# A change to a kernel

A Trainium2 kernel in Tile. Each change is traced through the code before it is run; then its result is given, and at the end why.

## The inputs

From the reference program:

~~~python
D_MODEL = 1024
BATCH = 1
SEQ = 256
DEPTH = 1
GRID_W = 64
CTX_LEN = 256
HG_DIM = 128
HG_WIDTH = D_MODEL // 2
HG_HEADS = HG_WIDTH // HG_DIM
MLP_WIDTH = D_MODEL - HG_WIDTH
MLP_HEADS = 4
MLP_DIM = MLP_WIDTH // MLP_HEADS
MLP_CHUNK = 128
SCAN_CHUNK = 32
MIX_WIDTH = HG_WIDTH + MLP_WIDTH
PROJ_WIDTH = 5 * HG_WIDTH + 2 * MLP_WIDTH
D_FF = 2816
CONV_W = 3
EPS = 1e-6
PLE_DIM = 256
BRANCH_WIDTH = D_MODEL // 2
N_BRANCH = 3
FOX_HEAD_DIM = 64
FOX_HEADS = BRANCH_WIDTH // FOX_HEAD_DIM
FOX_WIDTH = FOX_HEADS * FOX_HEAD_DIM
FOX_BLOCK = 128
SC_WIDTH = BRANCH_WIDTH
SC_KERNEL = 3
DN_HEAD_DIM = 128
DN_HEADS = BRANCH_WIDTH // DN_HEAD_DIM
DN_WIDTH = DN_HEADS * DN_HEAD_DIM
DN_CONV = 4
DN_CHUNK = 64
D_FF_2 = 128 * ((8 * D_MODEL // 3 + 127) // 128)
FFN_CONV = 3
IN_SIZES = (3 * FOX_WIDTH, FOX_HEADS, 3 * SC_WIDTH, 3 * DN_WIDTH, DN_HEADS, DN_HEADS, DN_WIDTH, N_BRANCH * D_MODEL)
IN_WIDTH = sum(IN_SIZES)
_drawn_inputs = setup_inputs
def setup_inputs(seed=0):
    out = dict(first_inputs(seed))
    for name, value in second_inputs(seed + 1).items():
        if name != "x":
            out[name + "_2"] = value
    return out
def setup_inputs(seed=0):
    import zlib
    import numpy as np
    out = dict(_drawn_inputs(seed))
    spreads = {}
    factors = {'ctx': 8.0,
     'c_ctx': 8.0,
     'hg_norm': 2.909,
     'sgu_norm_g': 2.85,
     'sgu_norm_b': 8.0,
     'b_spatial': 2.812,
     'conv_b': 8.0,
     'g_mix_2': 2.927,
     'fox_q_gain_2': 132.15,
     'fox_k_gain_2': 200.0,
     'dn_norm_gain_2': 34.179,
     'g_ffn_2': 14.934,
     'g_ple_2': 200.0,
     'w_ple_gate_2': 24.336,
     'p_2': 8.0,
     'b_fox_f_2': 6.396,
     'w_ple_2': 8.0}
    for name, (base, spread) in spreads.items():
        noise = np.random.default_rng([zlib.crc32(name.encode()), seed]).standard_normal(out[name].shape)
        drawn = base * np.exp(spread * noise) if base else spread * noise
        out[name] = __import__('jax').numpy.asarray(drawn.astype(out[name].dtype))
    for name, factor in factors.items():
        out[name] = (out[name] * factor).astype(out[name].dtype)
    return out
~~~

## The kernel

This version passes the check below. Parts that the changes do not touch are left out, as marked.

~~~python
from itertools import chain
import numpy as np
import concourse.bass as bass
from concourse import mybir
F32 = mybir.dt.float32
F32R = mybir.dt.float32r
I32 = mybir.dt.int32
AF = mybir.ActivationFunctionType
ALU = mybir.AluOpType
AX = mybir.AxisListType
PSUM = bass.MemoryType.PSUM
EPS = 1e-6
NEG = -(2.0 ** 127)
HD = 128 ** -0.5
def view(a, dims):
    return bass.AP(a.tensor, a.offset, [list(a.ap[0])] + [list(d) for d in dims])
def bcol(a, n):
    return view(a, [[0, n]])
VEC = {}
_n = 0
for _name, _w in (
    ("c", 8), ("c_ctx", 8), ("norm_mix", 8), ("b_ada", 48), ("norm_ffn", 8), ("hg_norm", 4),
    ("conv_b", 22), ("conv_w", 198), ("norm_final", 8), ("g_mix", 8), ("g_ffn", 8), ("g_ple", 8),
    ("fox_q", 1), ("fox_k", 1), ("dn_gain", 1), ("sc_conv", 12), ("dn_conv", 48), ("ffn_conv", 132),
):
    VEC[_name] = _n
    _n += _w
# ... lines 28 to 51 stand in the diff
        for _ in g:
            pass
def interleave(main, fill, ratio=1.0):
    owed = 0.0
    alive = True
    for _ in main:
        owed += ratio
        while alive and owed >= 1.0:
            owed -= 1.0
            alive = next(fill, StopIteration) is not StopIteration
    for _ in fill:
        pass
class Net:
    def __init__(self, tc, A, out, dbg=None):
        self.tc, self.nc, self.A, self.out, self.dbg = tc, tc.nc, A, out, dbg or {}
    def dump(self, name, ap):
        if name in self.dbg:
            self.nc.sync.dma_start(self.dbg[name], ap)
    def plan_weights(self):
# ... lines 71 to 82 stand in the diff
        for j in range(4):
            add(("out1", j), A["w_out1"][j])
        for j in range(22):
            add(("up1", j), A["w_up1"][j])
        for j in range(11):
            add(("down1", j), A["w_down1"][j])
        for j in range(20):
            if j == 4:
                add(("in2s", 0), A["w_in2s"][0])
            add(("in2", j), A["w_in2"][j])
        for t in range(2):
            for half in range(2):
                for j in range(2):
                    add(("in2", 20 + 4 * t + 2 * half + j), A["w_in2"][20 + 4 * t + 2 * half + j])
                add(("br2", 2 * t + half), A["w_br2"][2 * t + half])
        for j in range(28, 32):
            add(("in2", j), A["w_in2"][j])
        for j in (4, 5):
            add(("br2", j), A["w_br2"][j])
        for j in range(4):
            add(("o2", j), A["w_o2"][j])
        for j in range(22):
            add(("up2", j), A["w_up2"][j])
        for j in range(11):
            add(("down2", j), A["w_down2"][j])
        add(("ple", 0), A["w_ple"][0])
        for j in range(4):
            add(("pg", j), A["w_pg"][j])
        self.plan = plan
        self.loaded, self.ready, self.used = 0, 0, 0
        self.raw, self.split = {}, {}
        self.by_pool = {("up1", j) for j in range(22)}
        self.also = {}
        self.place = {}
    def _load(self):
        key, ap, _ = self.plan[self.loaded]
        n = ap.shape[1]
        t = self.place.pop(key)() if key in self.place else self.wraw.tile([128, n], F32, tag="raw", name="raw")
        self.nc.sync.dma_start(t[:], ap)
        self.raw[key] = t
        self.loaded += 1
        for dst, src in self.also.pop(key, ()):
            self.nc.sync.dma_start(dst, src)
    def _split(self):
# ... lines 127 to 130 left out
        if sp:
            raw = self.raw.pop(key)
            parts = []
            if key[0] == "in2s":
                both = self.whi.tile([128, 8, 2, 16], F32R, tag="hi", name="both")
                src = raw[:].rearrange("p (k c) -> p k c", k=8)
                self.hilo(both[:, :, 0], both[:, :, 1], src)
                parts, n = both[:].rearrange("p k a c -> p k (a c)"), 0
# ... lines 139 to 142 left out
                hi = whi.tile([128, c.stop - at], F32R, tag="hi", name="hi")
# ... lines 144 to 150 left out
    def weights(self, key, look=1):
        assert self.plan[self.used][0] == key, (self.plan[self.used][0], key)
        self.used += 1
        while self.ready < min(self.used + look, len(self.plan)):
            self._split()
        while self.loaded < min(self.used + (10 if self.used < 8 else 4), len(self.plan)):
            self._load()
        return self.split.pop(key) if self.plan[self.used - 1][2] else self.raw.pop(key)
    def mm3(self, ps, wh, wl, xh, xl, start, stop):
        mm = self.nc.tensor.matmul
        mm(ps, wh, xh, start=start, stop=False)
        mm(ps, wl, xh, start=False, stop=False)
        mm(ps, wh, xl, start=False, stop=stop)
    @staticmethod
    def block(parts, i):
        c = slice(i % 8 * 128, i % 8 * 128 + 128)
        return [t[:, c] for t in parts[i // 8]]
# ... lines 168 to 172 left out
    def product(self, ps, parts, b0, K, xh, xl, tok=slice(0, 256)):
        for k in range(K):
            wh, wl = self.block(parts, b0 + k)
            self.mm3(ps, wh, wl, xh[:, k, tok], xl[:, k, tok], k == 0, k == K - 1)
    def panel(self, key, xh, xl, look=1):
        parts = self.weights(key, look)
        ps = self.pm.tile([128, 2, 256], F32, tag="mm", name="ps")
        for m in range(2):
            self.product(ps[:, m], parts, 8 * m, 8, xh, xl)
        return ps
    def pair(self, i, cols=256):
        return [self.hp.tile([128, 8, cols], F32R, tag=f"h{i}{p}", name=f"h{i}{p}") for p in "hl"]
# ... lines 185 to 187 left out
    def two_wide(self, keys, xh, xl, n, mid):
        parts = [self.weights(key, 2 - i) for i, key in enumerate(keys)]
        ps = [[self.pm.tile([128, n], F32, tag="mm", name="psw") for _ in range(2)] for _ in keys]
        for k in range(4):
            for p, t in zip(parts, ps):
                for m in range(2):
                    wh, wl = self.block(p, 8 * m + k)
                    self.mm3(t[m][:], wh, wl, xh[:, k], xl[:, k], k == 0, False)
        mid()
        for p, t in zip(parts, ps):
            for m in range(2):
                for k in range(4, 8):
                    wh, wl = self.block(p, 8 * m + k)
                    self.mm3(t[m][:], wh, wl, xh[:, k], xl[:, k], False, k == 7)
        return ps
    def two_panels(self, keys, xh, xl, mid=None):
        parts = [self.weights(key, 2 - i) for i, key in enumerate(keys)]
        ps = [self.pm.tile([128, 2, 256], F32, tag="mm", name="ps") for _ in keys]
        for k in range(4):
            for p, t in zip(parts, ps):
                for m in range(2):
                    wh, wl = self.block(p, 8 * m + k)
                    self.mm3(t[:, m], wh, wl, xh[:, k], xl[:, k], k == 0 and m == 0, False)
        if mid is not None:
            mid()
        for p, t in zip(parts, ps):
            for m in range(2):
                for k in range(4, 8):
                    wh, wl = self.block(p, 8 * m + k)
                    self.mm3(t[:, m], wh, wl, xh[:, k], xl[:, k], False, k == 7 and m == 1)
        return ps
    def panels(self, name, n, xh, xl):
        first = self.two_panels([(name, 0), (name, 1)], xh, xl)
        for j in range(n):
            yield j, first[j] if j < 2 else self.panel((name, j), xh, xl)
    def tokens(self, parts, xh, xl, b):
        ps = self.pm.tile([128, 256], F32, tag="mm", name="psv")
        t = slice(b * 128, b * 128 + 128)
        for k in range(8):
            wh, wl = self.rows_of(parts, k, 256)
            self.mm3(ps[:], xh[:, k, t], xl[:, k, t], wh, wl, k == 0, k == 7)
        return ps
    def rsqrt(self, r, x, n):
        nc = self.nc
        c = r.shape[1]
        v, t = (self.small.tile([128, c], F32, tag=t, name=t) for t in ("rv", "rt"))
# ... lines 234 to 242 left out
    def table(self, func, after):
        t = self.small.tile([128, 1], F32, tag="tbl", name="tbl")
        self.nc.scalar.activation(t[:], after, func, bias=self.eps[:], scale=0.0)
    def token_sums(self, acc):
        st = self.pc.tile([128, 2], F32, tag="ch", name="st")
        for b in range(2):
            self.nc.tensor.matmul(st[:, b : b + 1], acc[:, b * 128 : b * 128 + 128], self.ones[:, 0:1], start=True, stop=True)
        return st
    def rstd(self, acc, n):
        r = self.small.tile([128, 2], F32, tag="rstd", name="r")
        self.rsqrt(r[:], self.token_sums(acc)[:], n)
        return r
    def factor(self, acc, func=None):
        r = self.rstd(acc, 1024)
        if func is not None:
            self.table(func, r[:, 0:1])
        return self.keep(self.spread(r))
    def keep(self, ps):
        t = self.small.tile([128, 256], F32, tag="bcs", name="bcs", bufs=1)
        self.nc.scalar.copy(t[:], ps[:])
        return t
    def spread(self, cols):
        nc = self.nc
        dg = self.small.tile([128, 256], F32, tag="diag", name="dg", bufs=1)
        for b in range(2):
            nc.vector.tensor_scalar(dg[:, b * 128 : b * 128 + 128], self.eye, cols[:, b : b + 1], None, ALU.mult)
        ps = self.pc.tile([128, 256], F32, tag="ch", name="bc")
        nc.tensor.matmul(ps[:], self.ones, dg[:], start=True, stop=True)
        return ps
    def square_add(self, acc, x, first, gain=1.0):
        nc = self.nc
        if first:
            nc.scalar.activation(acc, x, AF.Square, scale=gain)
        else:
            sq = self.small.tile([128, 256], F32, tag="sq", name="sq")
            nc.scalar.activation(sq[:], x, AF.Square, scale=gain)
            nc.vector.tensor_tensor(acc, acc, sq[:], ALU.add)
# ... lines 280 to 288 stand in the diff
                self.hilo(hh[:, k], hl[:, k], h[:])
            else:
                sh = shift[:, k : k + 1]
                nc.scalar.activation(hh[:, k], h[:], AF.Identity, bias=sh)
                nc.vector.scalar_tensor_tensor(hl[:, k], h[:], sh, hh[:, k].bitcast(F32), ALU.add, ALU.subtract)
    def build(self):
        tc, nc, A = self.tc, self.nc, self.A
        from contextlib import ExitStack
        with ExitStack() as es:
            pool = lambda name, bufs, **kw: es.enter_context(tc.tile_pool(name=name, bufs=bufs, **kw))
            self.cpool = pool("cst", 1)
            self.wraw, self.whi, self.wlo = pool("wraw", 3), pool("whi", 4), pool("wlo", 4)
            self.small = pool("small", 2)
            self.res = pool("res", 2)
            self.hp = pool("h", 1)
            self.extra = None
            self.pm, self.pc = pool("pm", 4, space=PSUM), pool("pc", 4, space=PSUM)
            self.plan_weights()
            vec = self.cpool.tile([128, NV], F32, name="vec")
            nc.scalar.dma_start(vec[:], A["vec"])
            self.V = lambda name, n, at=0: vec[:, VEC[name] + at : VEC[name] + at + n]
# ... lines 310 to 317 stand in the diff
            self.lev = lambda n: cst[:, CST["lev"] + 128 * n : CST["lev"] + 128 * n + 128]
            self.ind = cst[:, CST["ind"] : CST["ind"] + 64]
            self.fold = cst[:, CST["fold"] : CST["fold"] + 16]
            self.eps = self.cpool.tile([128, 1], F32, name="eps")
            nc.vector.memset(self.eps[:], EPS)
            self.rows = self.cpool.tile([128, NR], F32, name="rows")
            self.also["in1", 6] = [(self.rows[:], A["rows"])]
            self.mod = self.cpool.tile([128, 48], F32, name="mod")
# ... lines 326 to 328 left out
            with tc.tile_pool(name="ple", bufs=1) as P, tc.tile_pool(name="plew", bufs=2) as W2:
                p = P.tile([128, 2, 256], F32, name="p")
                nc.scalar.dma_start(p[:].rearrange("p k t -> p (k t)"), A["pT"])
# ... lines 332 to 336 left out
    def mixer1(self, x):
        tc, nc, A, V = self.tc, self.nc, self.A, self.V
        ctxp = tc.tile_pool(name="mix1", bufs=1)
        P = ctxp.__enter__()
        work = tc.tile_pool(name="mix1w", bufs=2)
        W2 = work.__enter__()
        ctx = P.tile([128, 8, 256], F32, tag="ctx", name="ctx")
        self.also["in1", 0] = [(ctx[:].rearrange("p k t -> p (k t)"), A["ctxT"])]
        sgu = P.tile([128, 1024], F32, name="sgu")
# ... lines 346 to 353 stand in the diff
        nc.scalar.activation(cs[:, :, 1], V("c_ctx", 8), AF.Silu)
        def stats(t):
            acc = self.small.tile([128, 256], F32, tag="acc", name="acc")
# ... lines 357 to 362 stand in the diff
                w = self.weights(("ada", 8 * g + k))
                for j in range(4):
                    nc.tensor.matmul(ps[32 * j : 32 * j + 32], cs[:, k], w[:, 512 * j : 512 * j + 512],
                                     start=k == 0, stop=k == 7, tile_position=(0, 32 * j))
                if k < 7:
# ... lines 368 to 407 stand in the diff
                nc.scalar.activation(K[:, d, c], ps[:, 0:256], AF.Sigmoid, scale=-1.0)
                fc = W2.tile([128, 256], F32, tag="fc", name="fc")
                nc.scalar.activation(fc[:], ps[:, 256:512], AF.Sigmoid)
                nc.scalar.activation(Kc[:, d, c], ps[:, 256:512], AF.Sigmoid, scale=-1.0)
                if d == 0:
                    rev = view(fc[:, 255:256], [[-1, 256]])
                    nc.vector.tensor_tensor_scan(rev, rev, rev, 1.0, ALU.mult, ALU.min)
                    nc.vector.tensor_tensor(Kc[:, d, at : at + 255], Kc[:, d, at : at + 255], fc[:, 1:256], ALU.mult)
# ... lines 416 to 424 stand in the diff
            nc.vector.scalar_tensor_tensor(q, ps[:].rearrange("p a b -> p (a b)"), HD,
                                           sg[:].rearrange("p a b -> p (a b)"), ALU.mult, ALU.mult)
        def values(j, dst, blocks, func):
            parts = self.weights(("in1", j))
            half = (j % 2) * 256
            for b in range(blocks):
                ps = self.tokens(parts, hh, hl, b) if b < 2 else self.tokens(parts, hc, lc, b - 2)
                nc.scalar.activation(dst[:, b, half : half + 256], ps[:], func)
        S = P.tile([128, 8, 128], F32, name="S")
        Sx, oT = [], []
        for g in range(2):
            so = P.tile([128, 8, 128], F32, tag=f"f{g}", name="so")
            Sx.append(so[:, 0:4])
            oT.append(so[:, 4:8].rearrange("p (h b) t -> p h (b t)", h=2))
        def gla(g):
            at = g * 512
            f = fs[g]
            q = qt[:, at : at + 512]
            sg = S[:, 4 * g : 4 * g + 4]
            mul = lambda o, a, b: nc.vector.tensor_tensor(o, a, b, ALU.mult)
            ksum = W2.tile([128, 512], F32, tag="w", name="ksum", bufs=5)
            nc.vector.tensor_tensor(ksum[:], K[:, 0, at : at + 512], K[:, 1, at : at + 512], ALU.add)
            ps = self.pc.tile([128, 4, 128], F32, tag="ch", name="pss")
# ... lines 448 to 450 left out
            mul(sg, ps[:], view(self.eye, [[0, 4], [1, 128]]))
            mul(Q[:, 0, at : at + 512], q, f[:, 1])
            mul(Q[:, 1, at : at + 512], q, f[:, 0])
            yield
            tot = [f[:, 0], f[:, 1]]
            for n in range(8):
# ... lines 457 to 459 left out
                nc.scalar.copy(view(kx[:, 0:1], [[2 * B, nb], [B, 2], [1, B]]),
                               view(K[:, 0, at : at + 1], [[2 * B, nb], [1024 + B, 2], [1, B]]))
                ps = self.pc.tile([128, 4, 128], F32, tag="ch", name="pss")
                for i in range(4):
                    if n < 7:
                        qa = view(Q[:, 0, at + 128 * i : at + 128 * i + 1], [[2 * B, 64 // B], [1024 + B, 2], [1, B]])
                    elif i % 2 == 0:
                        qa = Q[:, 1, at + 128 * i + 128 : at + 128 * i + 256]
                    else:
                        qa = Q[:, 0, at + 128 * i - 128 : at + 128 * i]
                    nc.tensor.matmul(ps[:, i], kx[:, i * 128 : i * 128 + 128], qa, start=True, stop=True)
                if n < 7:
                    nc.vector.copy_predicated(sg, view(self.lev(n), [[0, 4], [1, 128]]).bitcast(I32), ps[:])
                else:
                    nc.scalar.copy(Sx[g], ps[:])
                two = lambda a, second: view(a[:, (B if second else 0) : (B if second else 0) + 1], [[2 * B, nb], [1, B]])
                one = lambda a, second: view(a[:, (1 if second else 0) : (1 if second else 0) + 1], [[2, nb], [0, B]])
                qf, qb = Q[:, 1, at : at + 512], Q[:, 0, at : at + 512]
                kf, kb = K[:, 0, at : at + 512], K[:, 1, at : at + 512]
                mul(two(qf, 1), two(qf, 1), one(tot[0], 0))
                mul(two(qb, 0), two(qb, 0), one(tot[1], 1))
                if n < 7:
# ... lines 482 to 484 left out
                    for d in range(2):
                        t = W2.tile([128, nb], F32, tag=f"tot{n}", name="tot")
                        mul(t[:], view(tot[d][:, 0:1], [[2, nb]]), view(tot[d][:, 1:2], [[2, nb]]))
                        new.append(t[:])
# ... lines 489 to 491 left out
        def outputs(g):
            st = self.pc.tile([128, 2, 2], F32, tag="ch", name="ost")
            for h in (2 * g, 2 * g + 1):
                at = h * 256
                sc = W2.tile([128, 2, 256], F32, tag="w", name="sc", bufs=5)
                ps = self.pc.tile([128, 2, 256], F32, tag="ch", name="psc")
                for b in range(2):
                    c = slice(at + b * 128, at + b * 128 + 128)
                    nc.tensor.matmul(ps[:, b], Kc[:, 0, c], Q[:, 1, at : at + 256], start=True, stop=False)
                    nc.tensor.matmul(ps[:, b], Kc[:, 1, c], Q[:, 0, at : at + 256], start=False, stop=True)
                nc.scalar.copy(sc[:], ps[:])
                v = lambda b: vt[:, b, h * 128 : h * 128 + 128]
                po = self.pc.tile([128, 256], F32, tag="ch", name="po")
                nc.tensor.matmul(po[:], v(2), sc[:, 0], start=True, stop=False)
                nc.tensor.matmul(po[:], v(3), sc[:, 1], start=False, stop=False)
                nc.tensor.matmul(po[:, 0:128], v(0), S[:, 2 * h], start=False, stop=False)
                nc.tensor.matmul(po[:, 128:256], v(0), Sx[g][:, 2 * (h % 2)], start=False, stop=False)
                nc.tensor.matmul(po[:, 0:128], v(1), Sx[g][:, 2 * (h % 2) + 1], start=False, stop=False)
                nc.tensor.matmul(po[:, 128:256], v(1), S[:, 2 * h + 1], start=False, stop=True)
                nc.scalar.copy(oT[g][:, h % 2], po[:])
                sq = self.small.tile([128, 256], F32, tag="sq", name="sq")
                nc.scalar.activation(sq[:], po[:], AF.Square)
                for b in range(2):
                    nc.tensor.matmul(st[:, h % 2, b : b + 1], sq[:, b * 128 : b * 128 + 128], self.ones[:, 0:1], start=True, stop=True)
                yield
            self.head_sums[g] = st
        def heads(g):
            st = self.head_sums[g]
            r = self.small.tile([128, 4], F32, tag="rstd4", name="r4")
            self.rsqrt(r[:], st[:].rearrange("p h b -> p (h b)"), 128)
            for i in range(2):
                h = 2 * g + i
                o = oT[g][:, i]
                nc.vector.tensor_tensor(o, o, sz[:, h], ALU.mult)
                bc = self.spread(r[:, 2 * i : 2 * i + 2])
                nc.vector.tensor_tensor(o, o, bc[:], ALU.mult)
                self.hilo(mh[:, 4 + h], ml[:, 4 + h], o)
        sz = P.tile([128, 4, 256], F32, tag="qt", name="sz")
        def zgates(j):
            g = j - 12
            ps = self.panel(("in1", j), hh, hl)
            sg = W2.tile([128, 2, 256], F32, tag="w", name="sg", bufs=5)
            nc.scalar.activation(sg[:], ps[:], AF.Sigmoid)
            for m in range(2):
                nc.vector.scalar_tensor_tensor(sz[:, 2 * g + m], ps[:, m], V("hg_norm", 1, 2 * g + m), sg[:, m], ALU.mult, ALU.mult)
        gv = P.tile([128, 2, 512], F32, name="gv")
        ug = P.tile([128, 4, 256], F32, name="ug")
        def ugates(j):
            ps = self.panel(("in1", j), hh, hl)
            nc.scalar.activation(ug[:, 2 * (j - 10) : 2 * (j - 10) + 2], ps[:], AF.Gelu)
        mh, ml = self.pair(1)
        def spatial():
            for b in range(2):
# ... lines 545 to 560 left out
                ps = self.pc.tile([128, 4, 128], F32, tag="ch", name="psz")
                for h in range(4):
                    nc.tensor.matmul(ps[:, h], y[:, h * 128 : h * 128 + 128], wsp[:, h], start=True, stop=False)
                    nc.tensor.matmul(ps[:, h], self.ones[0:1], bsp[0:1, h * 128 : h * 128 + 128], start=False, stop=True)
# ... lines 565 to 569 left out
        def more(j):
            for _ in range(self.ada_after[j]):
                next(later)
        def fill():
# ... lines 574 to 582 left out
            for j in (12, 13):
                for _ in range(2):
                    next(sp, None)
                zgates(j)
                yield
        def fill0():
            queries(3)
            more(3)
            yield
            for j in (4, 5):
                gates(j)
                more(j)
                yield
            for j in (6, 7):
                values(j, vt, 4, AF.Copy)
                more(j)
                yield
        def main1():
            o = outputs(0)
            for i, _ in enumerate(gla(1)):
                if i % 4 == 1:
                    next(o, None)
# ... lines 605 to 614 stand in the diff
        interleave(gla(0), fill0(), 0.6)
        interleave(main1(), fill(), 0.4)
        for g in range(2):
            heads(g)
        self.dump("mod", self.mod[:, 16:48])
        x1 = self.res.tile([128, 8, 256], F32, tag="x", name="x1")
        acc = self.small.tile([128, 256], F32, tag="acc", name="acc", bufs=2)
        A2 = self.small.tile([128, 8], F32, tag="A2", name="A2", bufs=1)
        nc.vector.scalar_tensor_tensor(A2[:], self.mod[:, 32:40], 1.0, V("norm_ffn", 8), ALU.add, ALU.mult)
        g = self.pair(0, 258)
        sh = view(self.mod[:, 24:25], [[1, 8], [0, 2]])
        nc.scalar.copy(g[0][:, :, 256:258], sh)
        nc.vector.tensor_tensor(g[1][:, :, 256:258], sh, g[0][:, :, 256:258].bitcast(F32), ALU.subtract)
        for j, ps in self.panels("out1", 4, mh, ml):
            for m in range(2):
                i = 2 * j + m
                nc.vector.scalar_tensor_tensor(x1[:, i], ps[:, m], self.mod[:, 16 + i : 17 + i], x[:, i], ALU.mult, ALU.add)
                self.square_add(acc[:], x1[:, i], i == 0)
# ... lines 633 to 635 left out
        self.acc, self.g, self.A2 = acc, g, A2
        self.dump("x1", x1[:])
# ... lines 638 to 640 left out
    def head_norm(self, o, s, hh, hl):
        nc = self.nc
        st = self.pc.tile([4, 256], F32, tag="ch", name="hst")
        for h in range(4):
            sq = self.small.tile([128, 256], F32, tag="sq", name="sq")
            nc.scalar.activation(sq[:], o[h], AF.Square)
            nc.tensor.matmul(st[:], self.ind[:, 15 - h : 19 - h], sq[:], start=h == 0, stop=h == 3)
        r = self.small.tile([4, 256], F32, tag="hrs", name="hrs", bufs=1)
# ... lines 649 to 654 left out
        for h in range(4):
            bc = self.pc.tile([128, 256], F32, tag="ch", name="hbc")
            nc.tensor.matmul(bc[:], bcol(self.pick[:, h : h + 1], 128), self.rr[:], start=True, stop=True)
            t = self.small.tile([128, 256], F32, tag="h", name="h")
            nc.vector.tensor_tensor(t[:], o[h], bc[:], ALU.mult)
            self.hilo(hh[:, h], hl[:, h], t[:])
    def ffn1(self, x1):
        tc, nc, V = self.tc, self.nc, self.V
        x2 = self.res.tile([128, 8, 256], F32, tag="x", name="x2")
        with (tc.tile_pool(name="ffn1", bufs=1) as P, tc.tile_pool(name="ffn1w", bufs=2) as W2,
# ... lines 665 to 668 left out
            def gated(j, a, g, ba=None):
                g = g.rearrange("p (r c) -> p r c", r=4)
                acc = W2.tile([128, 4, 64], F32, tag="cacc", name="cacc")
# ... lines 672 to 690 left out
            hh, hl = self.pair(1)
            bcs = []
# ... lines 693 to 696 left out
            bc = bcs[0]
# ... lines 698 to 710 left out
            acc = [self.small.tile([128, 256], F32, tag="acc", name="acc", bufs=2) for _ in range(2)]
            gain = self.small.tile([128, 8], F32, tag="A2", name="gain2", bufs=1)
# ... lines 713 to 721 left out
        self.acc, self.g, self.gain, self.extra = acc, g, gain, None
        return x2
    def between(self, x2):
        nc, V = self.nc, self.V
# ... lines 726 to 733 left out
        def finish():
            t = self.small.tile([128, 2], F32, tag="rt", name="rt")
            self.rsqrt_of(r[:], v1, t)
            bc = self.spread(r)
# ... lines 738 to 741 left out
    def down(self, key, ah, al):
        parts = None
        for m in range(8):
            ps = self.pm.tile([128, 256], F32, tag="mm", name="psd")
            for k in range(22):
                b = 22 * m + k
                if b % 16 == 0:
                    parts = self.weights((key, b // 16))
                wh, wl = self.block(parts, b % 16)
                self.mm3(ps[:], wh, wl, ah[:, k], al[:, k], k == 0, k == 21)
            yield m, ps
    def mixer2(self, x2):
        tc, nc, A, V = self.tc, self.nc, self.A, self.V
        rows = self.rows
        ctxp = tc.tile_pool(name="mix2", bufs=1)
        P = ctxp.__enter__()
        work = tc.tile_pool(name="mix2w", bufs=2)
        W2 = work.__enter__()
        mul = lambda o, a, b: nc.vector.tensor_tensor(o, a, b, ALU.mult)
        qk_panels = self.panels("in2", 4, *self.g)
        first = next(qk_panels)
        x, both, finish = self.between(x2)
        hh, hl = self.pair(1)
# ... lines 765 to 778 left out
        st = self.pc.tile([16, 256], F32, tag="ch", name="fst")
        for j, ps in chain([first], qk_panels):
# ... lines 781 to 788 left out
        ps = self.pm.tile([32, 256], F32, tag="mm", name="pss")
# ... lines 790 to 792 left out
        fs = W2.tile([32, 256], F32, tag="w", name="fs", bufs=7)
        nc.scalar.copy(fs[:], ps[:])
        pt = self.pm.tile([128, 2, 16], F32, tag="mm", name="pst")
# ... lines 796 to 832 left out
            b = self.pc.tile([128, 256], F32, tag="ch", name="fbc")
# ... lines 834 to 836 left out
        vt = P.tile([128, 2, 512], F32, name="vt")
        for j in (4, 5):
            parts = self.weights(("in2", j))
# ... lines 840 to 848 left out
        dst_ = self.pc.tile([8, 256], F32, tag="ch", name="dst")
# ... lines 850 to 868 left out
            b = self.pc.tile([128, 256], F32, tag="ch", name="dbc")
# ... lines 870 to 875 left out
        def fox():
# ... lines 877 to 879 left out
            def scores(h):
                hp, hf = divmod(h, 2)
# ... lines 882 to 886 left out
                ps = self.pc.tile([128, 384], F32, tag="ch", name="fps")
# ... lines 888 to 908 left out
                pT = self.pc.tile([128, 384], F32, tag="ch", name="pT")
# ... lines 910 to 913 left out
            def outs(h):
                pq = turned.pop(h)
                rw = slice(64 * (h % 2), 64 * (h % 2) + 64)
                if h % 2 == 0:
                    done["py"] = self.pc.tile([128, 256], F32, tag="ch", name="py")
# ... lines 919 to 940 left out
        mm = nc.tensor.matmul
        def delta_scores(h):
# ... lines 943 to 946 left out
            ps = self.pc.tile([128, 384], F32, tag="ch", name="dps")
# ... lines 948 to 955 left out
            pk = self.pc.tile([128, 384], F32, tag="ch", name="pk")
# ... lines 957 to 962 left out
            pq = self.pc.tile([128, 384], F32, tag="ch", name="pq")
# ... lines 964 to 966 left out
            pv = self.pc.tile([128, 2, 128], F32, tag="ch", name="pv")
# ... lines 968 to 970 left out
        def delta_inverse(g):
            s = slice(4 * g, 4 * g + 4)
            rep4 = lambda a: view(a, [[0, 4], [1, 128]])
            for n in range(7):
                py = self.pc.tile([128, 4, 128], F32, tag="ch", name="iy")
# ... lines 976 to 987 left out
                    pz = self.pc.tile([128, 4, 128], F32, tag="ch", name="iz")
                    for i in range(4):
                        mm(pz[:, i], XT[:, 4 * g + i], Y[:, i], start=True, stop=True)
                pt = self.pc.tile([128, 4, 128], F32, tag="ch", name="it")
# ... lines 992 to 998 left out
            ps = lambda: self.pc.tile([128, 4, 128], F32, tag="ch", name="pu")
# ... lines 1000 to 1014 left out
                po = self.pc.tile([128, 256], F32, tag="ch", name="dpo")
# ... lines 1016 to 1040 left out
        def branch(t):
            yh, yl = done[("sc", "fox", "dn")[t]]
            if t == 0:
                mgt.append(P.tile([128, 8, 256], F32, tag="sc", name="mg"))
            mg = mgt[0]
            gates = []
            if t == 2:
                gates = done["gates"]
            for half in range(2):
                if t < 2:
                    gates = []
                    for j in range(2):
                        yield from gate(20 + 4 * t + 2 * half + j, gates)
                parts = self.weights(("br2", 2 * t + half))
                for pr in range(2):
                    ps = self.pm.tile([128, 2, 256], F32, tag="mm", name="psb")
# ... lines 1057 to 1117 left out
        for _ in branch(2):
# ... lines 1119 to 1122 left out
        acc = self.small.tile([128, 256], F32, tag="acc", name="acc", bufs=2)
        g = self.pair(0)
        for j, ps in self.panels("o2", 4, gh, gl):
# ... lines 1126 to 1132 left out
        self.acc, self.g = acc, g
# ... lines 1134 to 1137 left out
    def ffn2(self, x3):
        tc, nc, V = self.tc, self.nc, self.V
        x4 = self.res.tile([128, 8, 256], F32, tag="x", name="x4")
        with (tc.tile_pool(name="ffn2", bufs=1) as P, tc.tile_pool(name="ffn2w", bufs=2) as W2):
# ... lines 1142 to 1155 left out
            hh, hl = self.pair(1)
            bcs = []
# ... lines 1158 to 1161 left out
            bc = bcs[0]
# ... lines 1163 to 1169 left out
            acc = self.small.tile([128, 256], F32, tag="acc", name="acc", bufs=2)
# ... lines 1171 to 1178 left out
        self.dump("x4", x4[:])
        return x4
    def ple(self, x4, P, W2, ph, pl):
        tc, nc, A, V = self.tc, self.nc, self.A, self.V
        pw = P.tile([128, 8, 256], F32, name="pw")
        parts = self.weights(("ple", 0), 2)
        for j in range(4):
            ps = self.pm.tile([128, 2, 256], F32, tag="mm", name="psp")
            for m in range(2):
                self.product(ps[:, m], parts, 2 * (2 * j + m), 2, ph, pl)
            nc.scalar.copy(pw[:, 2 * j : 2 * j + 2], ps[:])
        bc = self.factor(self.acc, AF.Sigmoid)
        for j, ps in self.panels("pg", 4, *self.g):
            s = slice(2 * j, 2 * j + 2)
            t = W2.tile([128, 2, 256], F32, tag="sgp", name="sgp")
            nc.vector.tensor_tensor(t[:], ps[:], view(bc[:], [[0, 2], [1, 256]]), ALU.mult)
# ... lines 1195 to 1198 left out
def arrays_of(i):
    i = {k: np.asarray(v) for k, v in i.items()}
    def fm(v):
        return v.reshape(-1, 128).T
    def act(a):
        t, n = a.shape
        return a.T.reshape(n // 128, 128, t).transpose(1, 0, 2).reshape(128, -1)
    def panels(w, cols=256, moving=()):
        k, n = w.shape
        p = w.reshape(k // 128, 128, n // cols, cols // 128, 128).transpose(2, 1, 3, 0, 4).reshape(n // cols, 128, -1)
        p = np.ascontiguousarray(p)
        for j in moving:
            p[j] = w[:, j * cols : j * cols + cols].reshape(k // 128, 128, cols).transpose(1, 0, 2).reshape(128, -1)
        return p
    def down(w):
        return w.reshape(22, 128, 8, 128).transpose(2, 0, 1, 3).reshape(11, 16, 128, 128).transpose(0, 2, 1, 3).reshape(11, 128, -1)
    def taps(w):
        t, n = w.shape
        return w.reshape(t, n // 128, 128).transpose(2, 1, 0).reshape(128, -1)
    f = 2816
    two = lambda v: np.concatenate([v, v])[:, None]
    vec = {
        "c": fm(i["c"][0]), "c_ctx": fm(i["c_ctx"]), "norm_mix": fm(i["norm_mix"][0]), "b_ada": fm(i["b_ada"][0]),
        "norm_ffn": fm(i["norm_ffn"][0]), "hg_norm": fm(i["hg_norm"][0]), "conv_b": fm(i["conv_b"][0]),
        "conv_w": taps(i["conv_w"][0].reshape(9, f)), "norm_final": fm(i["norm_final"]), "g_mix": fm(i["g_mix_2"][0]),
        "g_ffn": fm(i["g_ffn_2"][0]), "g_ple": fm(i["g_ple_2"][0]), "fox_q": two(i["fox_q_gain_2"][0]),
        "fox_k": two(i["fox_k_gain_2"][0]), "dn_gain": fm(i["dn_norm_gain_2"][0]), "sc_conv": taps(i["sc_conv_w_2"][0]),
        "dn_conv": taps(i["dn_conv_w_2"][0]), "ffn_conv": taps(i["ffn_conv_w_2"][0]),
    }
    row = lambda v: np.broadcast_to(v[None, :], (128, v.size))
# ... lines 1229 to 1234 stand in the diff
    at = [0]
    for n in (1536, 8, 1536, 1536, 4, 4, 512, 3072):
        at.append(at[-1] + n)
    col = lambda n: w2[:, at[n] : at[n + 1]]
    gates = col(7).reshape(1024, 3, 1024)[:, [1, 0, 2]].reshape(1024, 3072)
    w_in2 = np.concatenate([col(0), col(3), col(2), col(6), gates], axis=1)
    w_in2s = np.concatenate([col(1), col(5), col(4)], axis=1)
    br = np.concatenate([panels(i["w_branch_2"][0, n], 512) for n in (1, 0, 2)])
    a = {
        "vec": np.concatenate([vec[k] for k in VEC], axis=1), "cst": constants(),
# ... lines 1245 to 1251 stand in the diff
        "w_ple": panels(i["w_ple_2"][0], 1024), "w_pg": panels(i["w_ple_gate_2"][0], 256),
    }
    return {k: np.ascontiguousarray(v) for k, v in a.items()}
def kernel(**inputs):
    import concourse.bacc as _bacc
    import concourse.tile as _tile
    from concourse.bass_utils import run_bass_kernel_spmd as _run
# ... lines 1259 to 1265 left out
    return np.ascontiguousarray(r.results[0]["outT"].transpose(3, 1, 2, 0).reshape(1, 256, 1024))
~~~

## The check

Each version is built for the chip and then run in the instruction-level simulator with its race detector on. The run must end, and the outputs must be finite and agree with the reference within bounds. A version can fail by a data race, a semaphore race, a deadlock, NaN or inf, wrong values, a read of memory that it has not written, or a refusal by the build. The simulator fills memory that was never written with NaN and refuses most reads of bytes that still belong to an earlier tile. Tile gives a tile its slot at its first write; tiles of one tag take their slots in the order in which the code first writes them, while other ready work may be reordered; a deadlock over slots is found when the kernel is built.

## Change 1, to the kernel above

~~~diff
--- before.py
+++ after.py
@@ -28,24 +28,24 @@
 NV = _n
 ROW = {"b_fox": 0, "dt": 8, "a_log": 12}
 NR = 16
-CST = {"eye": 0, "ones": 128, "low": 256, "triu": 384, "lev": 512, "ind": 1408, "fold": 1472}
-NC = 1472 + 16
+CST = {"eye": 0, "ones": 128, "fold": 256, "low": 272, "triu": 400, "lev": 528, "ind": 1424}
+NC = 1424 + 64
 def constants():
     r = np.arange(128)
     t = np.zeros((128, NC), np.float32)
-    t[:, 0:128] = np.eye(128)
-    t[:, 128:256] = 1.0
-    t[:, 256:384] = r[:, None] > r[None, :]
-    t[:, 384:512] = r[:, None] <= r[None, :]
+    at = lambda name, n=128, i=0: t[:, CST[name] + i : CST[name] + i + n]
+    at("eye")[:] = np.eye(128)
+    at("ones")[:] = 1.0
+    at("fold", 16)[:] = r[:, None] % 16 == np.arange(16)[None, :]
+    at("low")[:] = r[:, None] > r[None, :]
+    at("triu")[:] = r[:, None] <= r[None, :]
     for n in range(7):
         b = 1 << n
-        t[:, 512 + 128 * n : 640 + 128 * n] = (r[:, None] // (2 * b) == r[None, :] // (2 * b)) & (
-            r[:, None] // b != r[None, :] // b
-        )
-    t[:, 1408 + 15] = 1.0
-    t[:64, 1408 + 32 + 15] = 1.0
-    t[64:, 1408 + 32 + 16] = 1.0
-    t[:, 1472:1488] = r[:, None] % 16 == np.arange(16)[None, :]
+        at("lev", 128, 128 * n)[:] = (r[:, None] // (2 * b) == r[None, :] // (2 * b)) & (r[:, None] // b != r[None, :] // b)
+    ind = at("ind", 64)
+    ind[:, 15] = 1.0
+    ind[:64, 47] = 1.0
+    ind[64:, 48] = 1.0
     return t
 def run_all(*gens):
     for g in gens:
@@ -71,12 +71,13 @@
         A, plan = self.A, []
         def add(key, ap, split=True):
             plan.append((key, ap, split))
-        for j in range(8):
-            add(("ada", j), A["w_ada"][j], False)
         ada = iter(range(8, 24))
         self.ada_after = [0, 2, 2, 1, 2, 2, 2, 1, 1, 1, 1, 1, 0, 0]
         for j, n in enumerate(self.ada_after):
             add(("in1", j), A["w_in1"][j])
+            if j == 1:
+                for i in range(8):
+                    add(("ada", i), A["w_ada"][i], False)
             for _ in range(n):
                 i = next(ada)
                 add(("ada", i), A["w_ada"][i], False)
@@ -280,9 +281,9 @@
     def hilo(self, hi, lo, x, by=None):
         self.nc.scalar.copy(hi, x)
         (by or self.nc.vector).tensor_tensor(lo, x, hi.bitcast(F32), ALU.subtract)
-    def norm_split(self, x, bc, gain, hh, hl, shift=None):
+    def norm_split(self, x, bc, gain, hh, hl, shift=None, ks=range(8)):
         nc = self.nc
-        for k in range(8):
+        for k in ks:
             h = self.small.tile([128, 256], F32, tag="h", name="h")
             nc.vector.scalar_tensor_tensor(h[:], x[:, k], gain[:, k : k + 1], bc[:], ALU.mult, ALU.mult)
             if shift is None:
@@ -310,8 +311,8 @@
             x = self.res.tile([128, 8, 256], F32, tag="x", name="x")
             nc.scalar.dma_start(x[:].rearrange("p k t -> p (k t)"), A["xT"])
             cst = self.cpool.tile([128, NC], F32, name="cst")
-            nc.scalar.dma_start(cst[:, 0:256], A["cst"][:, 0:256])
-            self.also["in1", 1] = [(cst[:, 256:NC], A["cst"][:, 256:NC])]
+            nc.scalar.dma_start(cst[:, 0:272], A["cst"][:, 0:272])
+            self.also["ada", 7] = [(cst[:, 272:NC], A["cst"][:, 272:NC])]
             C = lambda name, n=128: cst[:, CST[name] : CST[name] + n]
             self.eye, self.ones, self.low, self.triu = C("eye"), C("ones"), C("low"), C("triu")
             self.ones_low = C("ones", 256)
@@ -346,8 +347,8 @@
         wsp = P.tile([128, 4, 128], F32, name="wsp")
         bsp = P.tile([1, 512], F32, name="bsp")
         self.also["in1", 5] = [(sgu[:], A["sgu"]), (wsp[:].rearrange("p h q -> p (h q)"), A["w_sp"]), (bsp[:], A["b_sp"])]
-        for k, (p, tag) in enumerate(zip([self.hp] * 4 + [P] * 3, ("h0h", "h0l", "h1h", "h1l", "K", "Kc", "vt"))):
-            self.place["ada", k] = lambda p=p, tag=tag: p.tile([128, 2048], F32, tag=tag, name="ada0")
+        for k, tag in enumerate(("K", "Kc", "vt")):
+            self.place["ada", k] = lambda tag=tag: P.tile([128, 2048], F32, tag=tag, name="ada0")
         cs = P.tile([128, 8, 32], F32, name="cs")
         nc.vector.memset(cs[:], 0.0)
         nc.scalar.activation(cs[:, :, 0], V("c", 8), AF.Silu)
@@ -357,6 +358,21 @@
             for k in range(8):
                 self.square_add(acc[:], t[:, k], k == 0)
             return self.factor(acc)
+        def ada0(t):
+            w = self.weights(("ada", t))
+            ps = self.pc.tile([128, 256], F32, tag="ch", name="psa")
+            for k in range(8):
+                j = 32 * (k % 4)
+                nc.tensor.matmul(ps[j : j + 32], cs[:, k], w[:, 256 * k : 256 * k + 256], start=k < 4, stop=k >= 4, tile_position=(0, j))
+            r = W2.tile([128, 256], F32, tag="w", name="adar", bufs=5)
+            nc.scalar.copy(r[:], ps[:])
+            pt = self.pc.tile([128, 2, 2], F32, tag="ch", name="pta")
+            for m in range(2):
+                nc.tensor.matmul(pt[:, m], r[:, 128 * m : 128 * m + 128], self.fold[:, 0:2], start=True, stop=True)
+            nc.vector.tensor_tensor(view(modc[:, 0, t : t + 1], [[16, 2], [8, 2]]), view(pt[:, 0, 0:1], [[1, 2], [2, 2]]),
+                                    view(V("b_ada", 1, t), [[0, 2], [8, 2]]), ALU.add)
+            a = view(A1[:, 0, t : t + 1], [[8, 2]])
+            nc.vector.scalar_tensor_tensor(a, view(modc[:, 0, 8 + t : 9 + t], [[16, 2]]), 1.0, bcol(V("norm_mix", 1, t), 2), ALU.add, ALU.mult)
         def ada(g):
             ps = self.pm.tile([128, 512], F32, tag="mm", name="psa")
             for k in range(8):
@@ -368,40 +384,33 @@
                     yield
             r = W2.tile([128, 512], F32, tag="w", name="adar", bufs=5)
             nc.scalar.copy(r[:], ps[:])
-            pt = self.pc.tile([128, 4, 4, 2], F32, tag="ch", name="pta")
+            pt = self.pc.tile([128, 4, 4], F32, tag="ch", name="pta")
             for m in range(4):
-                nc.tensor.matmul(pt[:, m], r[:, 128 * m : 128 * m + 128], view(self.eye, [[32, 4], [1, 2]]), start=True, stop=True)
-            for s in range(2 if g == 0 else 1):
-                dst = modc[:, s] if g == 0 else self.mod[:, 16 * g : 16 * g + 16]
-                nc.vector.tensor_tensor(dst.rearrange("p (j m) -> p m j", j=4), pt[:, :, :, s],
-                                        V("b_ada", 16, 16 * g).rearrange("p (j m) -> p m j", j=4), ALU.add)
+                nc.tensor.matmul(pt[:, m], r[:, 128 * m : 128 * m + 128], view(self.eye, [[32, 4]]), start=True, stop=True)
+            nc.vector.tensor_tensor(self.mod[:, 16 * g : 16 * g + 16].rearrange("p (j m) -> p m j", j=4), pt[:],
+                                    V("b_ada", 16, 16 * g).rearrange("p (j m) -> p m j", j=4), ALU.add)
             yield
         modc = P.tile([128, 2, 16], F32, name="modc")
-        first = ada(0)
-        next(first)
-        bcx = stats(x)
-        run_all(first)
         A1 = P.tile([128, 2, 8], F32, name="A1")
-        for s in range(2):
-            nc.vector.scalar_tensor_tensor(A1[:, s], modc[:, s, 8:16], 1.0, V("norm_mix", 8), ALU.add, ALU.mult)
-        self.dump("modc", modc[:])
         hh, hl = self.pair(0)
         hc, lc = self.pair(1)
-        self.norm_split(x, bcx, A1[:, 0], hh, hl, modc[:, 0, 0:8])
         fs = [P.tile([128, 2, 512], F32, tag=f"f{g}", name="f") for g in range(2)]
         K = P.tile([128, 2, 1024], F32, tag="K", name="K")
         Kc = P.tile([128, 2, 1024], F32, tag="Kc", name="Kc")
         Q = P.tile([128, 2, 1024], F32, tag="ctx", name="Q")
         qt = P.tile([128, 1024], F32, tag="qt", name="qt")
         vt = P.tile([128, 4, 512], F32, tag="vt", name="vt")
-        def gates(j):
+        def gates(j, tiles=None):
             g, d = j // 3, j % 3 - 1
             f = fs[g]
-            parts = self.weights(("in1", j))
+            parts = self.weights(("in1", j)) if tiles is None else None
             for m in range(2):
-                ps = self.pm.tile([128, 512], F32, tag="mm", name="psf")
-                self.product(ps[:, 0:256], parts, 8 * m, 8, hh, hl)
-                self.product(ps[:, 256:512], parts, 8 * m, 8, hc, lc)
+                if tiles is None:
+                    ps = self.pm.tile([128, 512], F32, tag="mm", name="psf")
+                    self.product(ps[:, 0:256], parts, 8 * m, 8, hh, hl)
+                    self.product(ps[:, 256:512], parts, 8 * m, 8, hc, lc)
+                else:
+                    ps = tiles[m]
                 at = (2 * g + m) * 256
                 c = slice(at, at + 256)
                 nc.scalar.activation(f[:, d, m * 256 : m * 256 + 256], ps[:, 0:256], AF.Sigmoid)
@@ -416,9 +425,9 @@
                 else:
                     nc.vector.tensor_tensor_scan(fc[:], fc[:], fc[:], 1.0, ALU.mult, ALU.min)
                     nc.vector.tensor_tensor(Kc[:, d, at + 1 : at + 256], Kc[:, d, at + 1 : at + 256], fc[:, 0:255], ALU.mult)
-        def queries(j):
+        def queries(j, ps=None):
             g = j // 3
-            ps = self.panel(("in1", j), hh, hl)
+            ps = ps or self.panel(("in1", j), hh, hl)
             sg = W2.tile([128, 2, 256], F32, tag="w", name="sg", bufs=5)
             nc.scalar.activation(sg[:], ps[:], AF.Sigmoid)
             q = qt[:, g * 512 : g * 512 + 512]
@@ -605,10 +614,28 @@
                 yield
             yield from o
             yield from outputs(1)
-        queries(0)
-        self.norm_split(ctx, stats(ctx), A1[:, 1], hc, lc, modc[:, 1, 0:8])
+        bcx = stats(x)
+        pq, pf = self.weights(("in1", 0), 2), self.weights(("in1", 1))
+        bcc = stats(ctx)
+        ps_q = self.pm.tile([128, 2, 256], F32, tag="mm", name="ps")
+        ps_f = [self.pm.tile([128, 512], F32, tag="mm", name="psf") for _ in range(2)]
+        ada0(0)
+        for k in range(8):
+            if k < 7:
+                ada0(k + 1)
+            self.norm_split(x, bcx, A1[:, 0], hh, hl, modc[:, 0, 0:8], [k])
+            self.norm_split(ctx, bcc, A1[:, 1], hc, lc, modc[:, 1, 0:8], [k])
+            for m in range(2):
+                wh, wl = self.block(pq, 8 * m + k)
+                self.mm3(ps_q[:, m], wh, wl, hh[:, k], hl[:, k], k == 0 and m == 0, k == 7 and m == 1)
+            for m in range(2):
+                wh, wl = self.block(pf, 8 * m + k)
+                self.mm3(ps_f[m][:, 0:256], wh, wl, hh[:, k], hl[:, k], k == 0, False)
+                self.mm3(ps_f[m][:, 256:512], wh, wl, hc[:, k], lc[:, k], False, k == 7)
+        self.dump("modc", modc[:])
+        queries(0, ps_q)
         later = chain(ada(1), ada(2))
-        gates(1)
+        gates(1, ps_f)
         more(1)
         gates(2)
         more(2)
@@ -1229,6 +1256,9 @@
     rows = [i["b_fox_f_2"][0], i["dn_dt_bias_2"][0], i["dn_a_log_2"][0]]
     sgu = [i["sgu_norm_g"][0], i["sgu_norm_b"][0]]
     w_in1 = panels(i["w_in"][0], 256, (4, 5, 12, 13))[[6, 0, 2, 7, 1, 3, 4, 5, 12, 13, 10, 11, 8, 9]]
+    wa = i["w_ada"][0].reshape(8, 128, 3, 2048)
+    w_ada = np.concatenate([wa[:, :, 0].reshape(8, 128, 2, 8, 128).transpose(3, 1, 0, 2, 4).reshape(8, 128, 2048),
+                            wa[:, :, 1:].transpose(2, 0, 1, 3).reshape(16, 128, 2048)])
     up1 = i["w_up"][0].reshape(1024, 2, 22, 128).transpose(0, 2, 1, 3).reshape(1024, 2 * f)
     up2 = i["w_up_2"][0].reshape(1024, 2, 22, 128).transpose(0, 2, 1, 3).reshape(1024, 2 * f)
     w2 = i["w_in_2"][0]
@@ -1245,7 +1275,7 @@
         "rows": np.concatenate([row(v) for v in rows], axis=1), "sgu": np.concatenate([row(v) for v in sgu], axis=1),
         "xT": act(i["x"][0]), "ctxT": act(i["ctx"][0]), "pT": act(i["p_2"][0, 0]),
         "w_sp": i["w_spatial"][0].transpose(2, 0, 1).reshape(128, 512), "b_sp": i["b_spatial"][0].reshape(1, 512),
-        "w_ada": i["w_ada"][0].reshape(8, 128, 3, 2048).transpose(2, 0, 1, 3).reshape(24, 128, 2048), "w_in1": w_in1, "w_out1": panels(i["w_out"][0][np.r_[512:1024, 0:512]]),
+        "w_ada": w_ada, "w_in1": w_in1, "w_out1": panels(i["w_out"][0][np.r_[512:1024, 0:512]]),
         "w_up1": panels(up1, 256), "w_down1": down(i["w_down"][0]), "w_in2": panels(w_in2, 256, (4, 5)),
         "w_in2s": w_in2s.reshape(8, 128, 16).transpose(1, 0, 2).reshape(1, 128, 128),
         "w_br2": br, "w_o2": panels(i["w_o_2"][0], 256), "w_up2": panels(up2, 256), "w_down2": down(i["w_down_2"][0]),
~~~

### Trace

1. The diff, hunk by hunk.
   - `CST`/`constants()`: `fold` moves to 256..272, `low` 272, `triu` 400, `lev` 528, `ind` 1424, `NC` 1488.
   - `plan_weights`: ada 0..7 now follow in1 0 and in1 1.
   - `norm_split`: takes `ks`.
   - `build`: first `cst` DMA covers 0:272, the rest rides on `("ada", 7)`.
   - `mixer1`: ada 0..2 are placed in tags K, Kc, vt. New `ada0(t)` uses pc tag "ch" twice and W2 tag "w". `ada(g)` drops its second column.
   - `gates`/`queries` accept ready tiles. The new k loop holds three pm tiles.
   - Host: `w_ada` is reordered for the first 8 panels.

2. Constants. lev ends at 528 + 7·128 = 1424, ind ends at 1488, and both agree with `NC`. Old ind columns 15, 32+15 = 47 and 32+16 = 48 match the new ones. `self.ones_low = C("ones", 256)` is not changed: it reads columns 128..384. Before, these were ones (128..256) and low (256..384). Now they are ones (128..256), fold (256..272) and low columns 0..111 (272..384).

3. Is `ones_low` used as ones beside low? The name and width 256 say so: with low formerly at 256, the slice is exactly [ones | low]. No printed line uses `self.ones_low`; its use would be among the left-out lines, probably the masks of fox or delta in mixer2. Those lines are said not to be touched by the change. An attribute of 256 columns named this way that stays in a working kernel would be read somewhere. The fox scores tile `[128, 384]` has three 128 blocks for a causal 256×256 attention, and a cumulative sum over 256 tokens needs a ones block and a triangular block side by side. The wrong slice has as its second half a 16-column fold pattern, then low shifted right by 16 columns. Any such use gives finite but wrong values. The deciding use is left out, while the definition itself is printed and has plainly lost its meaning.

4. Does `self.fold` arrive before its use? It sits in 0:272, loaded by the first DMA, whose columns include 256..272. `self.fold[:, 0:2]` is [128, 2], with ones where r%16 = 0 and r%16 = 1. `cs` is [128, 8, 32], columns 0 and 1 set and the rest zero, so `ps` row 32a + 0 is c and 32a + 1 is c_ctx. Rows 32a + 16 and 32a + 17 come from zero columns of cs, so they hold 0 and add nothing. The fold therefore sums the four row groups. That closes the reduction.

5. `ada0` matmuls: k = 0..3 go to strips 0, 32, 64, 96 with start=True, and k = 4..7 accumulate in the same strips with stop=True. Each strip is its own quadrant, and the Trainium skill's PSUM page says that start clears bits only on the written quadrants of the bank. Each output is 32 partitions × 256 columns, with K = 128 rows. No strip loses its partial sum.

6. `pt` is [128, 2, 2]. For m = 0 and 1 start=True hits the same bank, but each is a single matmul. The data of m = 0 is kept because only bits are cleared.

7. Indices of the bias add. `pt[:, m, s]` is flat 2m + s. The input view [[1,2],[2,2]] iterates s outer and m inner. The output [[16,2],[8,2]] from `modc[:, 0, t]` is s·16 + m·8 + t. The bias [[0,2],[8,2]] is b_ada at t + 8m. All agree: m = 0 is shift t, m = 1 is scale t. For host panel t, `wa[:, :, 0]` is [8 k, 128, 2048], reshaped to (k, p, m, t, c), and transpose (3,1,0,2,4) gives (t, p, k, m, c). Column 256k + 128m + c is correct. The later panels use (g-1, k) order, hence key 8g + k, as before.

8. `A1` write: `view(A1[:, 0, t], [[8, 2]])` writes s = 0 and 1. The source `modc[:, 0, 8+t]` with step 16 has shape [128, 2], and `bcol` gives [128, 2]. Slicing `modc[:, 0, 8 + t : 9 + t]` at t = 7 is 15:16, in range. `V("b_ada", 1, t)` with stride 8 stays within the 48 entries.

9. The `ada(g)` change: `view(self.eye, [[32, 4]])` gives columns 0, 32, 64, 96, and pt[:, m] is [128, 4]. Row 32j of r holds the c product. The rearranged destination is (m, j) like pt. fp32 with a moving width of 4 is legal.

10. pm banks: `ps_q`, `ps_f[0]` and `ps_f[1]` hold three of four, each exactly 2 KiB. `ada0` uses pc. The `ps_f` halves: 0:256 starts at k = 0 and clears the bank, while 256:512 passes start False, so its bits are clear and it overwrites. `ps_q`: m = 0 starts and m = 1 does not, with the same effect. The m = 0 block of `mm3` at k = 0 starts only on its first product, so nothing is wiped. Is a group left open? `two_panels` has the same flag pattern across m.

11. Weights order: in1 0, in1 1, ada 0..7, then `ada_after[0]=0`, `ada_after[1]=2` add ada 8, 9 after in1 1. Consumption is in1 0 (look 2), in1 1, ada0(0..7), then `later` via more(1) for ada 8 and 9. The assertion holds.
   Raw slots: wraw has 3 bufs. `weights` on the first call has used = 1 and loads up to 11, so in1 0, in1 1, ada 0..7 and ada 8. ada 0..2 go to placed tiles, so ada 3..8 queue through raw. These are loads whose slots free as earlier tiles are read. in1 0 and 1 are split at once, since the first call brings ready to 2.
   Is in1 0 loaded before its split? The initial loads lie in left-out code, and the loading order is the plan's.

12. Slots K, Kc, vt: the ada tiles are read by ada0(0..2), and K is first written in gates(1) after the loop, so they free first. h0 and h1 pairs are no longer borrowed by ada. `view` for ctx: `self.also["in1", 0]` writes ctx before `stats(ctx)`. Q shares tag ctx and is written after all norm reads. The remaining cst DMA rides on ada 7, ahead of `lev` use in gla.

13. Small tiles: `factor` keeps in tag "bcs" with bufs=1. `bcx = stats(x)` and `bcc = stats(ctx)` are both alive now. bcc's first write, a scalar copy in `keep`, needs the sole slot of "bcs", which is freed only after bcx's last read in `self.norm_split(x, bcx, ...)` at k = 7. But in the loop, k = 0 already runs norm_split(ctx, bcc). Is there a cycle? `keep` is printed: `self.small.tile([128, 256], F32, tag="bcs", name="bcs", bufs=1)`, unchanged, and `stats` returns `self.factor(acc)`, which returns `self.keep(...)`. The bcc copy waits for the release of bcx. That release waits for the x normalisation at k = 7, which sits on Vector behind the ctx normalisation of k = 0 (small tag "h" rotates through 2 slots in code order), and that one reads bcc. The cycle is closed: ctx k = 0 needs bcc, bcc needs x k = 7, and the "h" tile of x k = 7 must be first written after that of ctx k = 0. No reordering escapes it. In the old code, bcx's last read preceded `stats(ctx)`, so one slot was enough.

14. Weighing. The slot cycle on "bcs" is certain from printed lines and is found when the kernel is built, before any value is computed. The `ones_low` slice would give wrong values later, if its use is as its name suggests, but it is met only after a successful build. The forecast is a deadlock over the single "bcs" slot.

Verdict before the run: it deadlocks (chance of passing: 3 in 100).

### Result

The version deadlocked.

~~~text
DeadlockException: Deadlock detected!
Tile bcs_251 (needed by I-252, InstTensorCopy from kernel.py::263) is waiting for a slot of tag 'bcs' (without tag= or offset=, a tile's tag is its name) of pool 'small' (bufs=1); all of that tag's slots are held by bcs_167.
Tile hi_624 (needed by I-626, InstTensorCopy from kernel.py::146) is waiting for a slot of tag 'hi' (without tag= or offset=, a tile's tag is its name) of pool 'whi' (bufs=4); all of that tag's slots are held by hi_172, hi_176, hi_182, hi_186.
Tile raw_762 (needed by I-763, InstDMACopy from kernel.py::122) is waiting for a slot of tag 'raw' (without tag= or offset=, a tile's tag is its name) of pool 'wraw' (bufs=3); all of that tag's slots are held by raw_256, raw_362, raw_748.
If the tiles on a line above must be live at the same time, raise bufs= for their tag or give some of them another tag.
  line 1293, in kernel: with _tile.TileContext(nc) as tc:
~~~

## Trying a fix

Step 13 found this fault: bcs_251, the ctx factor, waits at bufs=1 behind bcs_167, the x factor. The repair needs a second home; the idle "qt" slot adds no space. Step 3's `ones_low` slip is mended too, by putting `fold` before `eye`.

~~~diff
--- before.py
+++ after.py
@@ -29,5 +29,5 @@
 ROW = {"b_fox": 0, "dt": 8, "a_log": 12}
 NR = 16
-CST = {"eye": 0, "ones": 128, "fold": 256, "low": 272, "triu": 400, "lev": 528, "ind": 1424}
+CST = {"fold": 0, "eye": 16, "ones": 144, "low": 272, "triu": 400, "lev": 528, "ind": 1424}
 NC = 1424 + 64
 def constants():
@@ -358,5 +358,9 @@
             for k in range(8):
                 self.square_add(acc[:], t[:, k], k == 0)
-            return self.factor(acc)
+            if t is x:
+                return self.factor(acc)
+            bc = P.tile([128, 256], F32, tag="qt", name="bcc")
+            nc.scalar.copy(bc[:], self.spread(self.rstd(acc, 1024))[:])
+            return bc
         def ada0(t):
             w = self.weights(("ada", t))
~~~

Both factors can now be live: `qt` is first written in `queries(0)`, after the last ctx normalisation, so its slot is free and already 1024 columns wide. The waits for "hi" and "raw" should dissolve, since their readers follow the loop. Columns 144:400 are again ones beside low, and 0:272 still brings `fold`, `eye` and `ones`. The remaining risk is a left-out line that addresses a constant by number, or a later fault that the deadlock hid. Chance of passing: 85 in 100.

The patched version passed the check.

The run confirms that a second home for `bcc` cures the fault; the patched version was not run on a chip. The write of `q` in `queries(0)` now also waits for the last read of `bcc`. "their readers follow the loop" is false for "hi": the loop's `mm3` calls read the parts of `pq` and `pf`. The column reorder was not tested alone, so the need for it is not proven.

## Why change 1 failed

The rule comes from the message together with the stated slot order: tiles live at the same time need separate slots of their tag, and a wait closes into a cycle when the slot's release stands behind a use of the waiting tile. The original kernel finished every read of `bcx` before it called `stats(ctx)`, so one slot was enough.

On a chip. The build stops while the instructions are being ordered, so no program exists and nothing reaches a chip.

The trace in hindsight. The forecast was right. Step 13 decided it: the first line of the message names the sole `bcs` slot. The k = 7 release and the `h` order are read from the code, not from the message. Step 11 has a false count, "the first call brings ready to 2". With `used` at 1 and `look` 2 the loop runs until `ready` is 3, and the third entry is `ada` 0, which is not split. The verdict does not depend on it. Step 3 rested on left-out lines and a guess that `ones_low` "would be read somewhere". Neither run shown settles it: the first build stopped before any value was computed, and the patched version puts ones beside `low` again. Step 11 also left the early loads to unseen code.

To carry over. When a change interleaves two passes that ran one after the other, list each helper result now alive in both and compare that number with the `bufs` of its tag, down to tiles made inside helpers such as `keep`.
